# A change to a kernel

A Trainium2 kernel in raw Bass for eight cores. Each change is traced through the code before it is run; then its result is given, and at the end why.

## The inputs

From the reference program:

~~~python
D_MODEL = 1024
BATCH = 8
SEQ = 2048
DEPTH = 4
CTX_LEN = 256
GRID_W = 64
HEAD_DIM = 64
N_Q_HEADS = 8
N_KV_HEADS = 2
Q_PER_KV = N_Q_HEADS // N_KV_HEADS
ATTN_WIDTH = N_Q_HEADS * HEAD_DIM
KV_WIDTH = N_KV_HEADS * HEAD_DIM
POOL_WINDOWS = (2, 4, 8, 16)
N_POOL_GROUPS = len(POOL_WINDOWS)
POOL_WIDTH = D_MODEL - ATTN_WIDTH
POOL_GROUP_DIM = POOL_WIDTH // N_POOL_GROUPS
IN_WIDTH = ATTN_WIDTH + 2 * KV_WIDTH + POOL_WIDTH
MIX_WIDTH = ATTN_WIDTH + POOL_WIDTH
WINDOW = 128
Q_BLOCK = 128
ROPE_BASE = 10000.0
ROPE_FREQS = HEAD_DIM // 4
D_FF_DENSE = 2816
N_EXPERTS = 8
TOP_K = 2
D_FF_EXPERT = 3584
N_DENSE = (DEPTH + 1) // 2
N_MOE = DEPTH // 2
ALPHA = (2 * DEPTH) ** 0.25
BETA = (8 * DEPTH) ** -0.25
LN_EPS = 1e-6
NEG_INF = -1e30
kernel_name = "hybrid_pool_window_gqa_moe_dit"
def setup_inputs(seed: int = 0) -> dict:
    key = jax.random.key(seed)
    ks = jax.random.split(key, 24)
    nrm = jax.random.normal
    f32 = jnp.float32
    d = D_MODEL
    return {
        "x": nrm(ks[0], (BATCH, SEQ, d), f32),
        "c": nrm(ks[1], (BATCH, d), f32),
        "ctx": nrm(ks[2], (BATCH, CTX_LEN, d), f32),
        "c_ctx": nrm(ks[3], (d,), f32),
        "w_ada": nrm(ks[4], (DEPTH, d, 6 * d), f32) * (0.5 * d ** -0.5),
        "b_ada": nrm(ks[5], (DEPTH, 6 * d), f32) * 0.02,
        "w_in": nrm(ks[6], (DEPTH, d, IN_WIDTH), f32) * d ** -0.5,
        "w_pool": nrm(ks[7], (DEPTH, N_POOL_GROUPS, POOL_GROUP_DIM, POOL_GROUP_DIM), f32) * POOL_GROUP_DIM ** -0.5,
        "pool_scale": 1.0 + 0.02 * nrm(ks[8], (DEPTH, POOL_WIDTH), f32),
        "sink": 0.5 * nrm(ks[9], (DEPTH, N_Q_HEADS), f32),
        "w_out": nrm(ks[10], (DEPTH, MIX_WIDTH, d), f32) * (BETA * MIX_WIDTH ** -0.5),
        "ln_g": 1.0 + 0.02 * nrm(ks[11], (DEPTH, 2, d), f32),
        "ln_b": 0.02 * nrm(ks[12], (DEPTH, 2, d), f32),
        "dense_w1": nrm(ks[13], (N_DENSE, d, D_FF_DENSE), f32) * d ** -0.5,
        "dense_w3": nrm(ks[14], (N_DENSE, d, D_FF_DENSE), f32) * d ** -0.5,
        "dense_w2": nrm(ks[15], (N_DENSE, D_FF_DENSE, d), f32) * (BETA * D_FF_DENSE ** -0.5),
        "router": nrm(ks[16], (N_MOE, d, N_EXPERTS), f32) * d ** -0.5,
        "moe_w1": nrm(ks[17], (N_MOE, N_EXPERTS, d, D_FF_EXPERT), f32) * d ** -0.5,
        "moe_w3": nrm(ks[18], (N_MOE, N_EXPERTS, d, D_FF_EXPERT), f32) * d ** -0.5,
        "moe_w2": nrm(ks[19], (N_MOE, N_EXPERTS, D_FF_EXPERT, d), f32) * (BETA * D_FF_EXPERT ** -0.5),
    }
~~~

## The kernel

This version passes the check below. Parts that the changes do not touch are left out, as marked.

~~~python
import numpy as np
import ml_dtypes
from contextlib import ExitStack
from itertools import chain
import concourse.bass as bass
import concourse.mybir as mybir
from concourse.bass_utils import run_bass_kernel_spmd
F32 = mybir.dt.float32
BF16 = mybir.dt.bfloat16
I32 = mybir.dt.int32
U32 = mybir.dt.uint32
AF = mybir.ActivationFunctionType
ALU = mybir.AluOpType
AX = mybir.AxisListType
D = 1024
KC = 8
NLAT = 2048
NCTX = 256
T = NLAT + NCTX
DEPTH = 4
TGS = [(0, 512), (512, 512), (1024, 512), (1536, 512), (2048, 256)]
NTILE = T // 128
POOL_WINDOWS = (2, 4, 8, 16)
FC_DENSE = 22
FC_MOE = 28
NEXP = 8
ALPHA = (2 * DEPTH) ** 0.25
LN_EPS = 1e-6
# ... lines 29 to 35 stand in the diff
NRW = 6
NRX = 10
BASE = 16512
SBUF_END = 229344
STOP = None
FULLFILL = False
class Tok:
    __slots__ = ("key", "sem", "val", "clock")
    def __init__(self, key, sem, val, clock):
        self.key, self.sem, self.val, self.clock = key, sem, val, clock
class DSem:
    __slots__ = ("key", "sem", "cnt")
    def __init__(self, key, sem):
        self.key, self.sem, self.cnt = key, sem, 0
class Reg:
    __slots__ = ("name", "w", "r", "ds")
    def __init__(self, name, ds=None):
        self.name, self.w, self.r, self.ds = name, None, {}, ds
# ... lines 54 to 57 left out
def _emit(E, item, v=None):
    waits, fns, sem, inc = item
# ... lines 60 to 63 left out
    if isinstance(fns, dict):
        fns = fns[v]
    if callable(fns):
        fns = [fns]
# ... lines 68 to 70 left out
    if sem is not None:
        ins.then_inc(sem, inc)
class Sched:
# ... lines 74 to 80 left out
    def dsem(self, name):
        if name not in self.dsems:
            self.dsems[name] = DSem("d_" + name, self.es.enter_context(
                self.nc.semaphore("dsem_%s%s" % (self.tag, name))))
        return self.dsems[name]
    def _deps(self, E, R, W, skip=None):
# ... lines 87 to 101 left out
    def _waits(self, E, deps):
        out = {}
        for t in sorted(deps, key=lambda t: -t.val):
            if E.seen.get(t.key, 0) >= t.val:
                continue
            out[t.key] = (t.sem, t.val)
# ... lines 108 to 117 left out
    def op(self, en, fns, R=(), W=()):
        E = self.eng[en]
        waits = self._waits(E, self._deps(E, R, W))
        E.cnt += 1
        self._push(E, (waits, fns, E.sem, 1))
        clock = dict(E.seen)
        clock[E.name] = E.cnt
        t = Tok(E.name, E.sem, E.cnt, clock)
        for r in R:
            r.r[E.name] = t
        for w in W:
            w.w = t
            w.r = {}
        return t
    def raw(self, en, fns, R=()):
        E = self.eng[en]
        waits = self._waits(E, self._deps(E, R, ()))
        self._push(E, (waits, fns, None, 0))
    def dma(self, qn, fn, R=(), W=(), ds=None, batch=False):
        E = self.eng[qn]
        ds = ds if ds is not None else W[0].ds
        waits = self._waits(E, self._deps(E, R, W, ds.key if batch else None))
        ds.cnt += 16
        self._push(E, (waits, fn, ds.sem, 16))
        t = Tok(ds.key, ds.sem, ds.cnt, dict(E.seen))
        for r in R:
            r.r[t.key] = t
        for w in W:
            w.w = t
            w.r = {}
        return t
# ... lines 149 to 152 left out
    def all_seen(self):
        full = {E.name: E.cnt for E in self.eng.values()}
        full.update({d.key: d.cnt for d in self.dsems.values()})
        return full
class Buf:
    __slots__ = ("ap", "reg")
    def __init__(self, ap, reg):
        self.ap, self.reg = ap, reg
class Ring:
    def __init__(self, bufs):
        self.bufs, self.i = bufs, 0
    def next(self):
        b = self.bufs[self.i % len(self.bufs)]
        self.i += 1
        return b
# ... lines 168 to 170 left out
    def reg(self, lo, hi, name, ds=None):
# ... lines 172 to 192 left out
def MM(out, lhsT, rhs, st=True, sp=True):
    return lambda h: h.matmul(out, lhsT, rhs, start=st, stop=sp)
def TR(out, in_, ident):
    return lambda h: h.transpose(out, in_, ident)
def ACTF(out, in_, func, **kw):
    return lambda h: h.activation(out=out, in_=in_, func=func, **kw)
def TT(out, a, b, op):
    return lambda h: h.tensor_tensor(out=out, in0=a, in1=b, op=op)
def TS(out, a, s1, s2, op0, op1=None):
    if op1 is None:
        return lambda h: h.tensor_scalar(out=out, in0=a, scalar1=s1, scalar2=None, op0=op0)
    return lambda h: h.tensor_scalar(out=out, in0=a, scalar1=s1, scalar2=s2, op0=op0, op1=op1)
def STT(out, a, s, b, op0, op1):
    return lambda h: h.scalar_tensor_tensor(out=out, in0=a, scalar=s, in1=b, op0=op0, op1=op1)
def RED(out, in_, op, axis=None):
    return lambda h: h.tensor_reduce(out=out, in_=in_, axis=(axis or AX.X), op=op)
def RECIP(out, in_):
    return lambda h: h.reciprocal(out=out, in_=in_)
def COPY(out, in_):
    return lambda h: h.tensor_copy(out=out, in_=in_)
def MEMSET(ap, v):
    return lambda h: h.memset(ap, v)
# ... lines 215 to 218 left out
def DMA(out, in_, **kw):
    return lambda h: h.dma_start(out=out, in_=in_, **kw)
def run(gen):
    for _ in gen:
        pass
class Bufs:
    def __init__(self, items):
        self.free = [(0.0, n, b) for n, b in enumerate(items)]
        self.n = len(items)
class Ev:
    def __init__(self):
        self.t = None
def OP(*need):
    return ("op", need)
def ANY(*need):
    return ("any", need)
def GET(pool):
    return ("get", pool)
def WAIT(ev):
    return ("ev", ev)
def LAT(t):
    return ("lat", t)
SQRT, SILU = 0.301, 0.501
TABLE_OF = {SQRT: "sqrt", SILU: "silu"}
class Flow:
# ... lines 244 to 248 left out
    def put(self, pool, item):
        pool.free.append((self.t, pool.n, item))
        pool.n += 1
    def set(self, ev):
        ev.t = self.t
# ... lines 254 to 259 left out
    def run(self, gens):
        t0 = min(self.at["pe"], self.at["dve"])
        live = [[n, g, t0, None] for n, g in enumerate(gens)]
        for T in live:
            self._step(T, None)
        while live:
# ... lines 266 to 303 left out
            assert best is not None, "tasks wait for one another"
# ... lines 305 to 316 left out
def build():
# ... lines 318 to 320 left out
        return nc.dram_tensor(name, list(shape), dt, kind="ExternalInput").ap()
    def dscr(name, shape, dt=F32):
        return nc.dram_tensor(name, list(shape), dt, kind="Internal").ap()
    xin = din("xin", [T, D])
    cc_d = din("cc", [128, KC, 2])
    bada_d = din("bada", [2, DEPTH, 6 * D])
# ... lines 327 to 338 left out
    w_ada = din("w_adaT", [DEPTH, 12, 2, 128, 4 * 512])
# ... lines 340 to 350 left out
    MODD = dscr("MODD", [DEPTH, 6, 2, D])
    S = Sched(nc, es, "")
    AR = Arena()
# ... lines 354 to 359 left out
    def buf(name, shape, dt, off, dsn=None, ar=AR, sch=None):
        t, size = place(name, shape, dt, off)
        ds = (sch or S).dsem(dsn) if dsn else None
        r = ar.reg(off, off + size, name, ds) if ar is not None else Reg(name, ds)
        return Buf(t[:], r)
    def ring(name, n, shape, dt, off, dsn=None, ar=AR, sch=None):
        size = int(np.prod(shape[1:])) * (4 if dt in (F32, I32, U32) else 2)
        return Ring([buf(name, shape, dt, off + i * size, (dsn + str(i)) if dsn else None, ar, sch)
                     for i in range(n)])
    cpos = [0]
    def const(name, shape, dt):
        t, size = place(name, shape, dt, cpos[0])
        cpos[0] += (size + 31) // 32 * 32
        assert cpos[0] <= 10240
        return t[:]
    constR = Reg("const", S.dsem("const"))
    IDB = const("idb", [128, 128], BF16)
    IDF = const("idf", [128, 128], F32)
    MASK = const("mask", [128, 384], BF16)
    TRI = const("tri", [128, 256], BF16)
    EDGE = const("edge", [128, 64], F32)
    RC = const("rc", [128, 32], F32)
    PSC = const("psc", [128, DEPTH * 4], F32)
    SK = const("sk", [128, DEPTH * 8], F32)
    ROUT = const("rout", [128, 2 * KC * NEXP], F32)
    CC = const("cc", [128, KC, 2], F32)
    CCB = const("ccb", [128, KC, 2], BF16)
    MODC = const("modc", [128, DEPTH, 64], F32)
# ... lines 388 to 394 left out
    PT_ = const("ptmp", [128, 2, 6, NEXP], F32)
    DSTF = const("dstf", [128, 6, 2], F32)
    DST = [const("dst%d" % i, [128, 1], U32) for i in range(2 * NTILE)]
    GW = const("gw", [128, NTILE, 2], F32)
    CNT = const("cnt", [128, NEXP], F32)
    NIF = const("nif", [128, 2, NEXP, 4], F32)
# ... lines 401 to 406 stand in the diff
    ccR, lgR, m8R, rtR, dstR, gwR, cntR, niR = [Reg(n) for n in ("cc", "lg", "m8", "rt", "dst", "gw", "cnt", "ni")]
    modcR = [Reg("modc%d" % i) for i in range(DEPTH)]
    moddR = [[Reg("modd%d_%d" % (i, w)) for w in range(6)] for i in range(DEPTH)]
    bstR = Ring([Buf(BST[:, i], Reg("bst%d" % i)) for i in range(4)])
    SM = Ring([Buf(SMT[:, i], Reg("sm%d" % i)) for i in range(8)])
    HdR = [Reg("Hd%d" % i) for i in range(NTILE)]
    O_VEC, O_A, O_Z, O_HL, O_XN, O_DYN = 10240, 26624, 63488, 79872, 96256, 102400
    O_RW, O_TMP = 181248, 205824
    VEC = [buf("vec%d" % i, [128, D], F32, O_VEC + i * 4096, "vec%d" % i) for i in range(4)]
    At, _ = place("A", [128, KC, T], BF16, O_A)
    At = At[:]
    Ar = [[AR.reg(O_A + k * T * 2 + i * 256, O_A + k * T * 2 + (i + 1) * 256, "A%d_%d" % (k, i))
           for i in range(NTILE)] for k in range(KC)]
    def new_A_regs():
        for k in range(KC):
            for i in range(NTILE):
                lo = O_A + k * T * 2 + i * 256
                Ar[k][i] = AR.reg(lo, lo + 256, "A%d_%d" % (k, i))
    def a_regs(ks, t0, n):
        return [Ar[k][i] for k in ks for i in range(t0 // 128, (t0 + n) // 128)]
# ... lines 427 to 430 left out
    PSB = es.enter_context(nc.psum_tensor("PSB", [128, 4096], F32))
    BK = [Buf(PSB[:, i * 512:(i + 1) * 512], Reg("bk%d" % i)) for i in range(8)]
    PR = Ring(BK[:6])
    PR8 = Ring(BK)
    TRB = (BK[6], BK[7])
    first = True
    for dst, src in ((CC, cc_d), (IDB, idb_d), (IDF, idf_d), (MASK, mask_d), (TRI, tri_d), (EDGE, edge_d),
                     (RC, rc_d), (PSC, psc_d), (SK, sink_d), (ROUT, rout_d)):
# ... lines 439 to 444 stand in the diff
                buf("bad", [128, 512], F32, O_TMP + 4096, "bad"))
    def ada_load(B, l, c):
        wb = B[0].next()
        for hf in range(2):
            S.dma("pool", DMA(wb.ap[:, hf * 4:(hf + 1) * 4, :].rearrange("p k n -> p (k n)"), w_ada[l, c, hf]),
                  W=[wb.reg], batch=True)
        return wb
    def ada_step(B, l, c, wb, PR):
        which, half = c // 2, c % 2
        bad = B[2]
        S.dma("sp", DMA(bad.ap[0:2, :], bada_d[:, l, c * 512:(c + 1) * 512]), W=[bad.reg])
        pb = PR.next()
        S.op("pe", [MM(pb.ap[0:2, :], CCB[:, k, :], wb.ap[:, k, :], k == 0, k == KC - 1) for k in range(KC)],
             R=[wb.reg, ccR], W=[pb.reg])
        rw = B[1].next()
        if which in (1, 4):
# ... lines 461 to 464 left out
        if which in (0, 1, 3, 4):
            wi = (0, 1, 3, 4).index(which)
# ... lines 467 to 477 left out
    def ada_gen(items, pr):
        B = ada_bufs()
        loads = []
        n = len(items)
        for j in range(min(3, n)):
            loads.append(ada_load(B, *items[j]))
        for j in range(n):
            ada_step(B, items[j][0], items[j][1], loads[j], pr)
            if j + 3 < n:
                loads.append(ada_load(B, *items[j + 3]))
            yield
# ... lines 489 to 492 left out
        last = (l == DEPTH - 1 and sub == 1)
        which = 2 if sub == 0 else 5
# ... lines 495 to 503 left out
    F = Flow()
# ... lines 505 to 508 left out
        for hf in range(2):
# ... lines 510 to 519 left out
    class Bnd:
        def __init__(self, l, sub, src, nxt, P, route=None, start=None):
# ... lines 522 to 644 left out
        def route_tile(self, i, s, z, zp, mv):
# ... lines 646 to 678 left out
            F.put(P["XF"], xf)
            yield OP(("dve", 0.2))
            S.op("dve", COPY(LG[:, i, :], lb.ap[:, 0:NEXP]), R=[lb.reg], W=[lgR])
            F.put(P["LG"], lb)
            rt["xb"][i] = xb
            F.set(self.done[i])
# ... lines 685 to 691 stand in the diff
        src = zt.ap.unsqueeze(1).to_broadcast([128, 3, D])
        for e in range(NEXP):
# ... lines 694 to 700 stand in the diff
        toks = [old.w] if old.w is not None else []
        for k, t in old.r.items():
            toks.extend(t if k == "*" else [t])
        base.r["*"] = toks
        new.r["*"] = []
        XY[which] = new
# ... lines 707 to 719 left out
        P = z_rings()
# ... lines 721 to 744 left out
        for kk in range(2):
# ... lines 746 to 758 left out
        for kk in range(2):
# ... lines 760 to 806 left out
        items, E.cap = E.cap, outer
# ... lines 808 to 822 left out
    def moe_prefetch(S_, l, n_ar):
        RW = ring("rw", NRW, [128, 2, KC, 128], BF16, O_RW, "rw", n_ar, S_)
# ... lines 825 to 830 left out
    def moe_pass(S_, p, l, XdR, n_ar, pre=None):
# ... lines 832 to 836 left out
        E, ESP = S_.eng["pe"], S_.eng["sp"]
# ... lines 838 to 840 left out
        aet, _ = place("ae", [128, KC, CAP], BF16, 137216)
# ... lines 842 to 845 left out
        AEr = [Reg("ae%d" % g, S_.dsem("ae%d" % g)) for g in range(3)]
# ... lines 847 to 850 left out
        G = [mk("g", [128, CAP], BF16, o) for o in goff]
# ... lines 852 to 986 left out
        st = {"l": l, "i": l // 2, "W2": [], "n13": 3 * FC_DENSE}
# ... lines 988 to 1018 left out
        for ev in need:
# ... lines 1020 to 1024 left out
        wb = st["wb"][j]
        t0 = g * 768 + sub * 384
# ... lines 1027 to 1046 left out
        for hf in range(2):
# ... lines 1048 to 1052 left out
        for ev in evs:
# ... lines 1054 to 1058 left out
    def mixer_weights(l, st=None):
        st = {} if st is None else st
# ... lines 1061 to 1065 left out
        return st
    def mixer_alloc(st):
        l = st["l"]
        for j in range(12, 17):
            st["W"].append(buf("win", [128, KC, 128], BF16, 102400 + (j - 12) * 2048, "wuv"))
            S.dma("pool", DMA(st["W"][j].ap.rearrange("p k n -> p (k n)"), w_inx[l, j]), W=[st["W"][j].reg], batch=True)
# ... lines 1072 to 1078 stand in the diff
        st["TMP"] = Bufs([(tm[0], tm[1])])
    def in_proj_tasks(st, P, ready):
        l = st["l"]
        last = (l == DEPTH - 1)
        out = []
        for g in range(len(TGS)):
            t0, n = TGS[g]
# ... lines 1086 to 1091 left out
        return out
    def in_proj_unit(st, P, g, c, need):
        for ev in need:
            yield WAIT(ev)
        yield WAIT(st["ready"])
        t0, n = TGS[g]
# ... lines 1098 to 1104 stand in the diff
                    for k in range(KC)], R=st["wqkR"] + ar, W=[pa.reg])
        if g == 4:
            yield OP(("act", 0.4))
            S.op("act", ACTF(dst.ap, pa.ap[:, :n], AF.Copy, scale=qs), R=[pa.reg], W=[dst.reg])
            F.put(P["G1"], (pa, pb))
            return
# ... lines 1111 to 1121 left out
    def v_unit(st, P, i, need):
        for ev in need:
            yield WAIT(ev)
        yield WAIT(st["ready"])
        pb, p2 = yield GET(P["G1"])
        yield OP(("pe", 0.5))
# ... lines 1128 to 1311 stand in the diff
        for j in range(4):
            S.dma("pool", DMA(st["WO"][j].ap, w_out[l, j * 256:(j + 1) * 256, :].rearrange("(a p) n -> p a n", p=128)),
                  W=[st["WO"][j].reg], batch=True)
    def out_proj(st, i, bs):
        for hf in range(2):
            S.op("pe", [MM(bs[hf].ap, At[:, k, i * 128:(i + 1) * 128],
# ... lines 1318 to 1324 left out
    run(ada_gen([(0, c) for c in range(4)], PR))
    rest = [(0, c) for c in range(4, 12)] + [(1, c) for c in range(12)]
    mx = mixer_weights(0)
# ... lines 1328 to 1330 left out
    P = psum_pools(z_rings(), 0, 2, 2)
    bnd = Bnd(0, 0, None, (0, 0), P)
    tiles = bnd.tasks(range(NTILE))
    F.run(tiles + in_proj_tasks(mx, P, bnd.done))
    for l in range(DEPTH):
        last = (l == DEPTH - 1)
        moe = l % 2 == 1
# ... lines 1338 to 1355 stand in the diff
        op = ("psum", lambda i, bs, mx=mx: out_proj(mx, i, bs), 3.6, lambda i: [])
        if not moe:
            P = psum_pools(z_rings(), 0, 3, 1)
            P["OP"] = P["G1"]
            ff = dense_begin(l)
            b0 = Bnd(l, 0, op, (l, 1), P)
            t0 = b0.tasks(range(nt))
            free, vec, fin = Ev(), Ev(), Ev()
# ... lines 1364 to 1368 left out
            tasks = list(t0)
# ... lines 1370 to 1385 left out
            mx = nx
        else:
# ... lines 1388 to 1390 left out
            tasks = b0.tasks(range(nt))
# ... lines 1392 to 1395 left out
                before = after
            F.run(tasks)
            route_end(rt)
            YdR = moe_pass(S, 0, l, rt["XdR"], AR, pre)
            overflow(l, rt["XdR"])
            VEC[:] = [buf("vec%d" % j, [128, D], F32, O_VEC + j * 4096, "vec%d" % j) for j in range(4)]
            vec_loads(l, 1)
            new_A_regs()
            P = psum_pools(z_rings(), 0, 2, 2)
            GA = ring("ga", 2, [128, D], F32, 144896, "ga").bufs
            GB = ring("gb", 2, [128, D], F32, 153088, "gb").bufs
            P["GA"] = Bufs([(GA[0], GB[0]), (GA[1], GB[1])])
            def gather(i, y2, YdR=YdR):
                for kk, b in enumerate(y2):
                    dst = DST[2 * i + kk]
                    S.dma("pool", lambda h, b=b, dst=dst: h.indirect_dma_start(
                        out=b.ap, out_offset=None, in_=Yd, in_offset=bass.IndirectOffsetOnAxis(dst, 0)),
                        R=[YdR, dstR], W=[b.reg])
                return y2
            if not last:
                mx = mixer_weights(l + 1)
# ... lines 1417 to 1420 left out
                tiles = bnd.tasks(range(nt))
# ... lines 1422 to 1425 left out
    for d in S.dsems.values():
        if d.key.startswith("d_z"):
            S.eng["sp"].h.wait_ge(d.sem, d.cnt)
# ... lines 1429 to 1431 left out
def _host_consts():
# ... lines 1433 to 1437 left out
    for p in range(128):
        d = p % 64
        blk = d // 16
        pos = row if blk < 2 else col
        ang = pos * freqs[d % 16]
        tabs[p, 0] = np.cos(ang)
        tabs[p, 1] = np.sin(ang) * (-1.0 if blk % 2 == 0 else 1.0)
# ... lines 1445 to 1452 stand in the diff
        for tt in range(hw):
            edge[:, gi, 0, tt] = 1.0 / (tt + hw)
        for ii in range(hw - 1):
            edge[:, gi, 1, ii] = 1.0 / (w - 1 - ii)
    tri = np.zeros((128, 256), np.float32)
    tri[:, 0:128] = (qi < j).astype(np.float32)
# ... lines 1459 to 1464 left out
    return dict(
        tabs=tabs,
        mask=mask.astype(ml_dtypes.bfloat16),
# ... lines 1468 to 1471 left out
        edge=edge.reshape(128, 64),
# ... lines 1473 to 1482 left out
    for kvg in range(2):
# ... lines 1484 to 1488 left out
    c_ = np.ascontiguousarray
# ... lines 1490 to 1500 left out
    wi = f(inp["w_in"])[:, :, _win_cols()].reshape(DEPTH, KC, 128, 17, 128)
# ... lines 1502 to 1526 left out
~~~

## The check

Each version is built for the chip and then run in the instruction-level simulator with its race detector on. The run must end, and the outputs must be finite and agree with the reference within bounds. A version can fail by a data race, a semaphore race, a deadlock, NaN or inf, wrong values, a read of memory that it has not written, or a refusal by the build. The simulator fills memory that was never written with NaN and refuses most reads of bytes that still belong to an earlier tile. The race detector takes semaphore waits and drains, with what follows from them, as order. Queue order serves between TensorE's matmuls and transposes, except in the row-tile case below; on another engine it does not order a compute instruction's write after an earlier compute instruction's read, whatever the distance. It also counts as data races, when nothing orders them, two engines on one PSUM bank and 32-partition quadrant, reads included; two matmuls from different row tiles of one tiling mode into one bank and quadrant; and two Pool instructions in which different Q7 cores both read or both write the same 16 partitions, the cores being counted from each operand's start partition. A wait on an engine's compute instruction covers its earlier compute instructions. Most reads of SBUF or PSUM bytes last written under another tensor's name are refused, padding included.

## Change 1, to the kernel above

~~~diff
--- before.py
+++ after.py
@@ -29,7 +29,7 @@
 LP = 2336
 ULAT = 8
 UCTX = 2072
-MASKNEG = -240000.0
+MASKBIG = 240000.0
 CAP = 1152
 REGION = 2 * CAP
 EGROUPS = [(0, 384), (384, 512), (896, 256)]
@@ -401,6 +401,7 @@
     NI = const("ni", [128, 2, NEXP, 4], I32)
     FLF = const("flf", [128, 2], F32)
     FLI = const("fli", [128, 2], I32)
+    NEG1 = const("neg1", [128, 128], F32)
     BST = const("bst", [128, 4, 12], F32)
     MV = const("mv", [128, 8, 4], F32)
     SMT = const("small", [128, 8, 4], F32)
@@ -439,6 +440,8 @@
         S.dma("sp", DMA(dst, src), W=[constR], batch=True)
     for b in BK:
         S.op("dve", MEMSET(b.ap, 0.0), W=[b.reg])
+    neg1R = Reg("neg1")
+    S.op("pool", MEMSET(NEG1, -1.0), W=[neg1R])
     S.op("act", ACTF(CCB, CC, AF.Silu), R=[constR], W=[ccR])
     def ada_bufs():
         return (ring("wa", 3, [128, KC, 512], BF16, O_RW, "wa"), ring("rows", 2, [128, 512], F32, O_TMP, "rows"),
@@ -685,7 +688,7 @@
     XY = {"x": Reg("Xd"), "y": Reg("Yd")}
     def fill_rows(which):
         dt = BF16 if which == "x" else F32
-        zt = buf("zero", [128, D], dt, O_XN, "zero")
+        zt = buf("zero", [128, D], dt, 102400, "zero")
         S.op("pool", MEMSET(zt.ap, 0.0), W=[zt.reg])
         lo, hi = (0, CAP if not FULLFILL else REGION) if which == "x" else (0, REGION)
         dst = Xd if which == "x" else Yd
@@ -694,7 +697,8 @@
             for r in range(e * REGION + lo, e * REGION + hi, 384):
                 S.dma("sp", DMA(dst[r:r + 384, :].rearrange("(j p) d -> p j d", p=128), src),
                       R=[zt.reg], W=[XY[which]], ds=zt.reg.ds, batch=True)
-                yield
+                yield LAT(5.0)
+                yield OP(("sp", 0.1))
     def epoch(which, name):
         old = XY[which]
         base, new = Reg(name + "b"), Reg(name)
@@ -1072,7 +1076,10 @@
         st["wuvR"] = [w.reg for w in st["W"][12:]]
         st["Q"] = [[buf("Q", [128, n], BF16, 112640 + c * T * 2 + t0 * 2) for t0, n in TGS] for c in range(4)]
         st["K"] = [[buf("K", [128, n], BF16, 131072 + c * T * 2 + t0 * 2) for t0, n in TGS] for c in range(2)]
-        st["V"] = [buf("V", [128, 128], BF16, 140288 + i * 256) for i in range(NTILE)]
+        st["VT"] = buf("V", [128, NTILE, 130], BF16, 140288)
+        st["V"] = [Buf(st["VT"].ap[:, i, :], Reg("V%d" % i)) for i in range(NTILE)]
+        ones = st["VT"].ap.rearrange("p t (g d) -> p (t g) d", g=2)[:, :, 64:65]
+        S.op("pool", MEMSET(ones, 1.0), W=[st["VT"].reg] + [v.reg for v in st["V"]])
         st["TAB"] = buf("TAB", [128, 2, NLAT], F32, 163584, "tab")
         S.dma("sp", DMA(st["TAB"].ap, tabs_d), W=[st["TAB"].reg])
         tm = ring("tmp", 2, [128, 512], F32, O_TMP).bufs
@@ -1098,7 +1105,7 @@
         W, TAB = st["W"], st["TAB"]
         ar = a_regs(range(KC), t0, n)
         dst = st["Q"][c][g] if c < 4 else st["K"][c - 4][g]
-        qs = 0.125 if c < 4 else 1.0
+        qs = -0.125 if c < 4 else 1.0
         pa, pb = yield GET(P["G1"])
         yield OP(("pe", 1.9 if g < 4 else 1.0))
         S.op("pe", [MM(pa.ap[:, :n], W[c].ap[:, k, :], At[:, k, t0:t0 + n], k == 0, k == KC - 1)
@@ -1128,184 +1135,306 @@
         S.op("pe", [MM(pb.ap[:, 0:128], At[:, k, i * 128:(i + 1) * 128], st["W"][16].ap[:, k, :], k == 0, k == KC - 1)
                     for k in range(KC)], R=st["wuvR"] + [Ar[k][i] for k in range(KC)], W=[pb.reg])
         yield OP(("act", 0.3))
-        S.op("act", ACTF(st["V"][i].ap, pb.ap[:, 0:128], AF.Copy), R=[pb.reg], W=[st["V"][i].reg])
+        S.op("act", ACTF(st["V"][i].ap.rearrange("p (g d) -> p g d", g=2)[:, :, 0:64],
+                         pb.ap[:, 0:128].rearrange("p (g d) -> p g d", g=2), AF.Copy),
+             R=[pb.reg, st["VT"].reg], W=[st["V"][i].reg])
         F.put(P["G1"], (pb, p2))
-    def pool_run(st):
+    def ada_tasks(items, P):
+        B = ada_bufs()
+        P["WA"] = Bufs(B[0].bufs)
+        return [ada_task(B, l, c, P) for l, c in items]
+    def ada_task(B, l, c, P):
+        which, half = c // 2, c % 2
+        bad = B[2]
+        wb = yield GET(P["WA"])
+        yield OP(("pool", 1.1))
+        for hf in range(2):
+            S.dma("pool", DMA(wb.ap[:, hf * 4:(hf + 1) * 4, :].rearrange("p k n -> p (k n)"), w_ada[l, c, hf]),
+                  W=[wb.reg], batch=True)
+        yield LAT(14.0)
+        b = yield GET(P["X"])
+        yield OP(("pe", 2.6))
+        S.dma("sp", DMA(bad.ap[0:2, :], bada_d[:, l, c * 512:(c + 1) * 512]), W=[bad.reg])
+        S.op("pe", [MM(b.ap[0:2, :], CCB[:, k, :], wb.ap[:, k, :], k == 0, k == KC - 1) for k in range(KC)],
+             R=[wb.reg, ccR], W=[b.reg])
+        F.put(P["WA"], wb)
+        rw = B[1].next()
+        yield LAT(1.0)
+        yield OP(("dve", 0.65))
+        if which in (1, 4):
+            S.op("dve", STT(rw.ap[0:2, :], b.ap[0:2, :], 1.0, bad.ap[0:2, :], ALU.add, ALU.add),
+                 R=[b.reg, bad.reg], W=[rw.reg])
+        else:
+            S.op("dve", TT(rw.ap[0:2, :], b.ap[0:2, :], bad.ap[0:2, :], ALU.add), R=[b.reg, bad.reg], W=[rw.reg])
+        if which >= 2:
+            S.dma("sp", DMA(MODD[l, which, :, half * 512:(half + 1) * 512], rw.ap[0:2, :]),
+                  R=[rw.reg], W=[moddR[l][which]] if half == 0 else [], ds=rw.reg.ds)
+            t = rw.reg.r[rw.reg.ds.key]
+            moddR[l][which].r.setdefault("*", [])
+            moddR[l][which].r["*"] = moddR[l][which].r["*"] + [t]
+        if which in (0, 1, 3, 4):
+            wi = (0, 1, 3, 4).index(which)
+            yield OP(("pe", 0.4))
+            S.op("pe", [MM(b.ap[:, j * 2:j * 2 + 2], rw.ap[0:2, j * 128:(j + 1) * 128], IDF[0:2, 0:2])
+                        for j in range(4)], R=[rw.reg, constR], W=[b.reg])
+            o = wi * 16 + half * 8
+            yield OP(("dve", 0.2))
+            S.op("dve", COPY(MODC[:, l, o:o + 8], b.ap[:, 0:8]), R=[b.reg], W=[modcR[l]])
+        F.put(P["X"], b)
+    def mixer_tasks(st, ada, fill):
         l = st["l"]
         last = (l == DEPTH - 1)
-        GO = range(4) if last else range(5)
+        nqb = 16 if last else NTILE
+        ngo = 4 if last else 5
+        P = {"SC": Bufs([(BK[0], BK[1]), (BK[2], BK[3])]), "PT": Bufs([BK[4], BK[5]]),
+             "OB": Bufs([BK[6]]), "X": Bufs([BK[7]])}
+        o = 145472
+        P["P"] = Bufs([buf("p", [128, 640], BF16, o + j * 1280) for j in range(4)])
+        P["PS"] = Bufs([buf("pt", [128, 640], BF16, o + (4 + j) * 1280) for j in range(5)])
+        o += 9 * 1280
+        P["ON"] = Bufs([buf("on", [128, 512], BF16, o + j * 1024) for j in range(4)])
+        o += 4096
+        gsm = [buf("gs", [128, 16], F32, o + j * 64) for j in range(6)]
+        gmr = [[Reg("gm%d_%d" % (j, k)) for k in range(4)] for j in range(6)]
+        for j in range(6):
+            for r in gmr[j]:
+                r.r["*"] = list(gsm[j].reg.r.get("*", []))
+        ev = {"u": [Ev() for _ in range(5)], "ug": [Ev() for _ in range(4)], "d": [Ev() for _ in range(4)],
+              "qb": [Ev() for _ in range(NTILE)]}
+        ucount = [0] * 4
+        Us = [buf("U", [128, LP], F32, O_Z + j * 9344) for j in range(4)]
+        Sw = buf("Sw", [128, LP], F32, O_VEC)
+        Dd = buf("Dd", [128, T], BF16, O_VEC + 9344)
+        WPt = buf("wp", [128, 4, 128], BF16, O_VEC + 13952, "wp")
+        TMPS = buf("edge", [128, 32], F32, O_VEC + 14976)
         LPE = (ULAT + NLAT + 8) if last else LP
         seqs = ((ULAT, 0, NLAT),) if last else ((ULAT, 0, NLAT), (UCTX, NLAT, NCTX))
         pads = ((0, ULAT), (ULAT + NLAT, LPE)) if last else ((0, ULAT), (ULAT + NLAT, UCTX), (UCTX + NCTX, LP))
-        Us = [buf("U", [128, LP], F32, 144896), buf("U", [128, LP], F32, 154240)]
-        U2 = buf("U", [128, LP], F32, 163584)
-        U3 = buf("U", [128, LP], F32, 195200)
-        Us += [U2, U3]
-        Dd = buf("Dd", [128, T], BF16, O_RW)
-        Sw = buf("Sw", [128, LP], F32, O_RW + 4608)
-        WPt = buf("wp", [128, 4, 128], BF16, 172928, "wp")
-        TMPS = buf("edge", [128, 32], F32, 174080)
         S.dma("pool", DMA(WPt.ap, w_pool[l].rearrange("g d e -> d g e")), W=[WPt.reg])
-        def proj(gi):
-            Up = Us[gi]
+        UR = [[Reg("u%d_%d" % (gi, g)) for g in range(5)] for gi in range(4)]
+        for gi in range(4):
             for lo, hi in pads:
-                S.op("dve", MEMSET(Up.ap[:, lo:hi], 0.0), W=[Up.reg])
-            for g in GO:
-                t0, n = TGS[g]
-                pb = PR.next()
-                S.op("pe", [MM(pb.ap[:, :n], st["W"][12 + gi].ap[:, k, :], At[:, k, t0:t0 + n], k == 0, k == KC - 1)
-                            for k in range(KC)], R=st["wuvR"] + a_regs(range(KC), t0, n), W=[pb.reg])
-                u0 = ULAT + t0 if g < 4 else UCTX
-                S.op("act", ACTF(Up.ap[:, u0:u0 + n], pb.ap[:, :n], AF.Copy), R=[pb.reg], W=[Up.reg])
-        def diff(gi):
-            w = POOL_WINDOWS[gi]
-            hw = w // 2
-            Up = Us[gi]
-            S.op("dve", TT(Sw.ap[:, 0:LPE - 1], Up.ap[:, 0:LPE - 1], Up.ap[:, 1:LPE], ALU.add), R=[Up.reg], W=[Sw.reg])
-            sh, ext = 2, LPE - 1
-            while sh < w:
-                ext -= sh
-                S.op("dve", TT(Sw.ap[:, 0:ext], Sw.ap[:, 0:ext], Sw.ap[:, sh:sh + ext], ALU.add), R=[Sw.reg], W=[Sw.reg])
-                sh *= 2
-            for bu, bd, n in seqs:
-                S.op("dve", STT(Dd.ap[:, bd:bd + n], Sw.ap[:, bu - hw:bu - hw + n], 1.0 / w,
-                                Up.ap[:, bu:bu + n], ALU.mult, ALU.subtract), R=[Sw.reg, Up.reg], W=[Dd.reg])
-                e0 = (gi * 2 + 0) * 8
-                S.op("dve", TT(TMPS.ap[:, 0:hw], Sw.ap[:, bu - hw:bu], EDGE[:, e0:e0 + hw], ALU.mult),
-                     R=[Sw.reg, constR], W=[TMPS.reg])
-                S.op("dve", TT(Dd.ap[:, bd:bd + hw], TMPS.ap[:, 0:hw], Up.ap[:, bu:bu + hw], ALU.subtract),
-                     R=[TMPS.reg, Up.reg], W=[Dd.reg])
-                if hw > 1:
-                    e1 = (gi * 2 + 1) * 8
-                    c0 = n - hw + 1
-                    S.op("dve", TT(TMPS.ap[:, 8:8 + hw - 1], Sw.ap[:, bu + c0 - hw:bu + n - hw],
-                                   EDGE[:, e1:e1 + hw - 1], ALU.mult), R=[Sw.reg, constR], W=[TMPS.reg])
-                    S.op("dve", TT(Dd.ap[:, bd + c0:bd + n], TMPS.ap[:, 8:8 + hw - 1], Up.ap[:, bu + c0:bu + n],
-                                   ALU.subtract), R=[TMPS.reg, Up.reg], W=[Dd.reg])
-        def mix(gi):
-            for g in GO:
-                t0, n = TGS[g]
-                pb = PR.next()
-                S.op("pe", MM(pb.ap[:, :n], WPt.ap[:, gi, :], Dd.ap[:, t0:t0 + n]), R=[WPt.reg, Dd.reg], W=[pb.reg])
-                S.op("act", ACTF(At[:, 4 + gi, t0:t0 + n], pb.ap[:, :n], AF.Identity,
-                                 scale=PSC[:, l * 4 + gi:l * 4 + gi + 1]), R=[pb.reg, constR], W=a_regs([4 + gi], t0, n))
-        for gi in range(4):
-            proj(gi)
-        for gi in range(4):
-            diff(gi)
-            mix(gi)
-    def attention(st, side=None, every=6):
-        l = st["l"]
-        last = (l == DEPTH - 1)
-        nqb = 16 if last else NTILE
-        Q, K, V = st["Q"], st["K"], st["V"]
-        PF = [buf("pf", [128, 640], F32, 144896 + j * 2560) for j in range(2)]
-        PN = [buf("pn", [128, 640], BF16, 150016 + j * 1280) for j in range(3)]
-        PTs = [buf("pt", [128, 640], BF16, 153856 + j * 1280) for j in range(3)]
-        SC = [(PSB[:, j * 1024:(j + 1) * 1024], [BK[2 * j].reg, BK[2 * j + 1].reg]) for j in range(2)]
-        PTP = [BK[4], BK[5]]
-        OB = [BK[6], BK[7]]
-        pairs = [(lc, qb, hh) for lc in range(4) for qb in range(nqb) for hh in range(2)]
-        info = {}
-        def kcols(kb):
-            return K[0]
-        def kap(kvg, p0, a, b):
-            out = []
-            while a < b:
-                g = min(a // 512, 4)
-                t0, n = TGS[g]
-                e = min(b, t0 + n)
-                out.append((K[kvg][g].ap[p0:p0 + 64, a - t0:e - t0], K[kvg][g].reg, a, e))
-                a = e
-            return out
-        def stage1(pi):
-            lc, qb, hh = pairs[pi]
-            kvg = lc // 2
-            head = lc * 2 + hh
-            p0 = hh * 64
-            sc, scr = SC[pi % 2]
+                S.op("pool", MEMSET(Us[gi].ap[:, lo:hi], 0.0), W=[Us[gi].reg])
+            for r in UR[gi]:
+                r.w = Us[gi].reg.w
+                r.r["*"] = list(Us[gi].reg.r.get("*", []))
+        def u_unit(g, h):
+            t0, n = TGS[g]
+            sc = yield GET(P["SC"])
+            u0 = ULAT + t0 if g < 4 else UCTX
+            yield OP(("pe", 3.7 if g < 4 else 1.9))
+            for q in range(2):
+                gi = 2 * h + q
+                S.op("pe", [MM(sc[q].ap[:, :n], st["W"][12 + gi].ap[:, k, :], At[:, k, t0:t0 + n], k == 0, k == KC - 1)
+                            for k in range(KC)], R=st["wuvR"] + a_regs(range(KC), t0, n), W=[sc[q].reg])
+            if h == 1:
+                F.set(ev["u"][g])
+            for q in range(2):
+                gi = 2 * h + q
+                e = yield ANY(("act", 0.56), ("dve", 0.62))
+                dst = Us[gi].ap[:, u0:u0 + n]
+                S.op(e, ACTF(dst, sc[q].ap[:, :n], AF.Copy) if e == "act" else COPY(dst, sc[q].ap[:, :n]),
+                     R=[sc[q].reg], W=[UR[gi][g]])
+                ucount[gi] += 1
+                if ucount[gi] == ngo:
+                    F.set(ev["ug"][gi])
+            F.put(P["SC"], sc)
+        def pool_diff():
+            for gi in range(4):
+                w = POOL_WINDOWS[gi]
+                hw = w // 2
+                Up = Us[gi]
+                ur = [Up.reg] + UR[gi]
+                yield WAIT(ev["ug"][gi])
+                yield OP(("pool", 5.4))
+                S.op("pool", TT(Sw.ap[:, 0:LPE - 1], Up.ap[:, 0:LPE - 1], Up.ap[:, 1:LPE], ALU.add), R=ur, W=[Sw.reg])
+                sh, ext = 2, LPE - 1
+                while sh < w:
+                    ext -= sh
+                    yield OP(("pool", 5.4))
+                    S.op("pool", TT(Sw.ap[:, 0:ext], Sw.ap[:, 0:ext], Sw.ap[:, sh:sh + ext], ALU.add),
+                         R=[Sw.reg], W=[Sw.reg])
+                    sh *= 2
+                yield OP(("dve", 2.8))
+                for bu, bd, n in seqs:
+                    S.op("dve", STT(Dd.ap[:, bd:bd + n], Sw.ap[:, bu - hw:bu - hw + n], 1.0 / w,
+                                    Up.ap[:, bu:bu + n], ALU.mult, ALU.subtract), R=[Sw.reg] + ur, W=[Dd.reg])
+                yield OP(("pool", 1.5))
+                for bu, bd, n in seqs:
+                    e0 = (gi * 2 + 0) * 8
+                    S.op("pool", TT(TMPS.ap[:, 0:hw], Sw.ap[:, bu - hw:bu], EDGE[:, e0:e0 + hw], ALU.mult),
+                         R=[Sw.reg, constR], W=[TMPS.reg])
+                    S.op("pool", TT(Dd.ap[:, bd:bd + hw], TMPS.ap[:, 0:hw], Up.ap[:, bu:bu + hw], ALU.subtract),
+                         R=[TMPS.reg] + ur, W=[Dd.reg])
+                    if hw > 1:
+                        e1 = (gi * 2 + 1) * 8
+                        c0 = n - hw + 1
+                        S.op("pool", TT(TMPS.ap[:, 8:8 + hw - 1], Sw.ap[:, bu + c0 - hw:bu + n - hw],
+                                        EDGE[:, e1:e1 + hw - 1], ALU.mult), R=[Sw.reg, constR], W=[TMPS.reg])
+                        S.op("pool", TT(Dd.ap[:, bd + c0:bd + n], TMPS.ap[:, 8:8 + hw - 1], Up.ap[:, bu + c0:bu + n],
+                                        ALU.subtract), R=[TMPS.reg] + ur, W=[Dd.reg])
+                for e_ in ev["u"][:ngo]:
+                    yield WAIT(e_)
+                for g in range(ngo):
+                    t0, n = TGS[g]
+                    b = yield GET(P["X"])
+                    yield OP(("pe", 0.4))
+                    S.op("pe", MM(b.ap[:, :n], WPt.ap[:, gi, :], Dd.ap[:, t0:t0 + n]), R=[WPt.reg, Dd.reg], W=[b.reg])
+                    yield OP(("act", 0.56))
+                    S.op("act", ACTF(At[:, 4 + gi, t0:t0 + n], b.ap[:, :n], AF.Identity,
+                                     scale=PSC[:, l * 4 + gi:l * 4 + gi + 1]), R=[b.reg, constR],
+                         W=a_regs([4 + gi], t0, n))
+                    F.put(P["X"], b)
+                F.set(ev["d"][gi])
+        groups = {}
+        def blocks(qb):
+            if qb >= 16:
+                return []
+            return list(range(max(qb - 1, 0), min(qb + 1, 15) + 1))
+        def pair(qb, kvg, j):
+            G = groups[qb, kvg]
+            head = kvg * 4 + j
+            lc, p0 = head // 2, (head % 2) * 64
             gq = min(qb // 4, 4)
-            t0 = TGS[gq][0]
-            Qb = Q[lc][gq]
-            Qh = Qb.ap[p0:p0 + 64, qb * 128 - t0:(qb + 1) * 128 - t0]
-            if qb >= 16:
-                kb0, kb1, nb = 0, -1, 0
-            else:
-                kb0, kb1 = max(qb - 1, 0), min(qb + 1, 15)
-                nb = (kb1 - kb0 + 1) * 128
-            lo = 512 - nb
-            fns, kregs = [], []
+            Qb = st["Q"][lc][gq]
+            q0 = qb * 128 - TGS[gq][0]
+            Qh = Qb.ap[p0:p0 + 64, q0:q0 + 128]
+            kb = blocks(qb)
+            nb = len(kb) * 128
+            nk, lo = nb + 256, 512 - nb
+            tiles = kb + [16, 17]
+            gs, gm = gsm[G["i"]], gmr[G["i"]][j]
+            sc = yield GET(P["SC"])
+            yield OP(("pe", 0.75))
+            sap = PSB[:, 0:1024] if sc[0] is BK[0] else PSB[:, 1024:2048]
+            fns, regs = [], [Qb.reg, constR, neg1R]
             if nb:
                 mm_ = []
-                if kb0 == qb - 1:
+                if kb[0] == qb - 1:
                     mm_.append((lo, 0))
-                if kb1 == qb + 1:
+                if kb[-1] == qb + 1:
                     mm_.append((512 - 128, 256))
-                segs = kap(kvg, p0, kb0 * 128, (kb1 + 1) * 128)
-                for ii, (kk, kr, a, b) in enumerate(segs):
-                    o = lo + a - kb0 * 128
-                    fns.append(MM(sc[:, o:o + b - a], Qh, kk, ii == 0, False))
-                    kregs.append(kr)
+                a, end, first = kb[0] * 128, (kb[-1] + 1) * 128, True
+                while a < end:
+                    g = a // 512
+                    e_ = min(end, (g + 1) * 512)
+                    Kb = st["K"][kvg][g]
+                    oc = lo + a - kb[0] * 128
+                    fns.append(MM(sap[:, oc:oc + e_ - a], Qh, Kb.ap[p0:p0 + 64, a - g * 512:e_ - g * 512], first, False))
+                    regs.append(Kb.reg)
+                    a, first = e_, False
                 for ii, (c_, mo) in enumerate(mm_):
-                    fns.append(MM(sc[:, c_:c_ + 128], IDB, MASK[:, mo:mo + 128], False, ii == len(mm_) - 1))
-            fns.append(MM(sc[:, 512:768], Qh, K[kvg][4].ap[p0:p0 + 64, :], True, True))
-            kregs.append(K[kvg][4].reg)
-            S.op("pe", fns, R=[Qb.reg, constR] + kregs, W=scr)
-            sm = SM.next()
-            skh = SK[:, l * 8 + head:l * 8 + head + 1]
-            nk = nb + 256
-            S.op("dve", RED(sm.ap[:, 0:1], sc[:, lo:768], ALU.max), R=scr, W=[sm.reg])
-            S.op("dve", TS(sm.ap[:, 1:2], sm.ap[:, 0:1], skh, -1.0, ALU.max, ALU.mult), R=[sm.reg, constR], W=[sm.reg])
-            pf = PF[pi % 2]
-            S.op("act", ACTF(pf.ap[:, 0:nk], sc[:, lo:768], AF.Exp, bias=sm.ap[:, 1:2], accum_out=sm.ap[:, 2:3]),
-                 R=scr + [sm.reg], W=[pf.reg, sm.reg])
-            sm2 = SM.next()
-            S.op("act", ACTF(sm2.ap[:, 0:1], skh, AF.Exp, bias=sm.ap[:, 1:2]), R=[sm.reg, constR], W=[sm2.reg])
-            info[pi] = (nk, nb, kb0, kb1, sm, sm2)
-        def stage1b(pi):
-            nk, nb, kb0, kb1, sm, sm2 = info[pi]
-            pf = PF[pi % 2]
-            S.op("dve", TT(sm2.ap[:, 1:2], sm2.ap[:, 0:1], sm.ap[:, 2:3], ALU.add), R=[sm.reg, sm2.reg], W=[sm2.reg])
-            S.op("dve", RECIP(sm2.ap[:, 3:4], sm2.ap[:, 1:2]), R=[sm2.reg], W=[sm2.reg])
-            pn = PN[pi % 3]
-            S.op("dve", TS(pn.ap[:, 0:nk], pf.ap[:, 0:nk], sm2.ap[:, 3:4], None, ALU.mult),
-                 R=[pf.reg, sm2.reg], W=[pn.reg])
-        def stage2(pi):
-            nk, nb, kb0, kb1 = info[pi][:4]
-            pn, ptp, pt = PN[pi % 3], PTP[pi % 2], PTs[pi % 3]
-            pv = ptp.ap.bitcast(BF16)
-            S.op("pe", [TR(pv[:, jb * 128:(jb + 1) * 128], pn.ap[:, jb * 128:(jb + 1) * 128], IDB)
-                        for jb in range(nk // 128)], R=[pn.reg, constR], W=[ptp.reg])
-            S.op("act", ACTF(pt.ap[:, 0:nk], pv[:, 0:nk], AF.Copy), R=[ptp.reg], W=[pt.reg])
-        def stage3(pi):
-            lc, qb, hh = pairs[pi]
-            kvg = lc // 2
-            nk, nb, kb0, kb1 = info[pi][:4]
-            p0 = hh * 64
-            pt = PTs[pi % 3]
-            ob = OB[(pi // 2) % 2]
-            tiles = (list(range(kb0, kb1 + 1)) if nb else []) + [16, 17]
-            S.op("pe", [MM(ob.ap[p0:p0 + 64, 0:128], V[tiles[jb]].ap[:, kvg * 64:(kvg + 1) * 64],
-                           pt.ap[:, jb * 128:(jb + 1) * 128], jb == 0, jb == len(tiles) - 1)
+                    fns.append(MM(sap[:, c_:c_ + 128], IDB, MASK[:, mo:mo + 128], False, ii == len(mm_) - 1))
+            fns.append(MM(sap[:, 512:768], Qh, st["K"][kvg][4].ap[p0:p0 + 64, :]))
+            regs.append(st["K"][kvg][4].reg)
+            sk = l * 8 + head
+            fns.append(MM(sap[:, 768:769], NEG1[0:1, :], SK[0:1, sk:sk + 1]))
+            S.op("pe", fns, R=regs, W=[b.reg for b in sc])
+            yield OP(("dve", 0.78))
+            S.op("dve", RED(gs.ap[:, j:j + 1], sap[:, lo:769], ALU.min), R=[b.reg for b in sc], W=[gm])
+            G["m"] += 1
+            if G["m"] == 4:
+                F.set(G["mev"])
+            pb = yield GET(P["P"])
+            yield OP(("act", 0.78))
+            S.op("act", ACTF(pb.ap[:, 0:nk], sap[:, lo:768], AF.Exp, bias=gs.ap[:, j:j + 1], scale=-1.0),
+                 R=[b.reg for b in sc] + [gm], W=[pb.reg])
+            F.put(P["SC"], sc)
+            tb = yield GET(P["PT"])
+            yield OP(("pe", 0.42))
+            tv = tb.ap.bitcast(BF16)
+            S.op("pe", [TR(tv[:, jb * 128:(jb + 1) * 128], pb.ap[:, jb * 128:(jb + 1) * 128], IDB)
+                        for jb in range(nk // 128)], R=[pb.reg, constR], W=[tb.reg])
+            F.put(P["P"], pb)
+            ps = yield GET(P["PS"])
+            e = yield ANY(("act", 0.7), ("dve", 0.7))
+            S.op(e, ACTF(ps.ap[:, 0:nk], tv[:, 0:nk], AF.Copy) if e == "act" else COPY(ps.ap[:, 0:nk], tv[:, 0:nk]),
+                 R=[tb.reg], W=[ps.reg])
+            F.put(P["PT"], tb)
+            if j == 0:
+                G["ob"] = yield GET(P["OB"])
+                F.set(G["oev"])
+            else:
+                yield WAIT(G["oev"])
+            ob = G["ob"]
+            yield OP(("pe", 0.42))
+            S.op("pe", [MM(ob.ap[:, j * 65:(j + 1) * 65], ps.ap[:, jb * 128:(jb + 1) * 128],
+                           st["V"][tiles[jb]].ap[:, kvg * 65:(kvg + 1) * 65], jb == 0, jb == len(tiles) - 1)
                         for jb in range(len(tiles))],
-                 R=[pt.reg] + [V[i].reg for i in tiles], W=[ob.reg])
-            if hh == 1:
-                S.op("act", ACTF(At[:, lc, qb * 128:(qb + 1) * 128], ob.ap[:, 0:128], AF.Copy),
-                     R=[ob.reg], W=[Ar[lc][qb]])
-        n = len(pairs)
-        for step in range(n + 3):
-            if step < n:
-                stage1(step)
-            if 0 <= step - 1 < n:
-                stage1b(step - 1)
-            if 0 <= step - 2 < n:
-                stage2(step - 2)
-            if 0 <= step - 3 < n:
-                stage3(step - 3)
-            if side is not None and step % every == every - 1:
-                next(side, None)
-        if side is not None:
-            run(side)
+                 R=[ps.reg, st["VT"].reg] + [st["V"][i].reg for i in tiles], W=[ob.reg])
+            F.put(P["PS"], ps)
+            G["n"] += 1
+            if G["n"] == 4:
+                F.set(G["ev"])
+        def group(qb, kvg):
+            G = groups[qb, kvg]
+            gs, gm = gsm[G["i"]], gmr[G["i"]]
+            sk = l * 8 + kvg * 4
+            yield WAIT(G["mev"])
+            yield OP(("dve", 0.2))
+            S.op("dve", TT(gs.ap[:, 4:8], gs.ap[:, 0:4], SK[:, sk:sk + 4], ALU.add), R=gm + [constR], W=[gs.reg])
+            yield OP(("act", 0.25))
+            S.op("act", ACTF(gs.ap[:, 8:12], gs.ap[:, 4:8], AF.Exp), R=[gs.reg], W=[gs.reg])
+            yield WAIT(G["ev"])
+            if kvg == 0:
+                groups[qb]["on"] = yield GET(P["ON"])
+                F.set(groups[qb]["ev"])
+            else:
+                yield WAIT(groups[qb]["ev"])
+            on, ob = groups[qb]["on"], G["ob"]
+            yield OP(("dve", 1.0))
+            ov = ob.ap[:, 0:260].rearrange("p (h d) -> p h d", h=4)
+            S.op("dve", TT(gs.ap[:, 12:16], ov[:, :, 64], gs.ap[:, 8:12], ALU.add), R=[ob.reg, gs.reg], W=[gs.reg])
+            S.op("dve", RECIP(gs.ap[:, 12:16], gs.ap[:, 12:16]), R=[gs.reg], W=[gs.reg])
+            S.op("dve", TT(on.ap[:, kvg * 256:(kvg + 1) * 256].rearrange("p (h d) -> p h d", h=4), ov[:, :, 0:64],
+                           gs.ap[:, 12:16].unsqueeze(2).to_broadcast([128, 4, 64]), ALU.mult),
+                 R=[ob.reg, gs.reg], W=[on.reg])
+            F.put(P["OB"], ob)
+            groups[qb]["n"] += 1
+            if groups[qb]["n"] < 2:
+                return
+            yield WAIT(ev["u"][min(qb // 4, 4)])
+            b = yield GET(P["X"])
+            yield OP(("pe", 0.35))
+            bv = b.ap.bitcast(BF16)
+            S.op("pe", [TR(bv[:, c * 128:(c + 1) * 128], on.ap[:, c * 128:(c + 1) * 128], IDB) for c in range(4)],
+                 R=[on.reg, constR], W=[b.reg])
+            F.put(P["ON"], on)
+            e = yield ANY(("act", 0.56), ("dve", 0.6))
+            dst = At[:, 0:4, qb * 128:(qb + 1) * 128]
+            sv = bv[:, 0:512].rearrange("p (c n) -> p c n", c=4)
+            S.op(e, ACTF(dst, sv, AF.Copy) if e == "act" else COPY(dst, sv), R=[b.reg], W=[Ar[c][qb] for c in range(4)])
+            F.put(P["X"], b)
+            F.set(ev["qb"][qb])
+        def filler():
+            for e_ in ev["u"][:ngo]:
+                yield WAIT(e_)
+            yield OP(("sp", 0.1))
+            yield from fill_rows(fill)
+        units = [u_unit(g, h) for g in range(ngo) for h in range(2)]
+        order = list(range(nqb)) if last else [16, 17] + list(range(16))
+        tasks = units[0:2]
+        nu = 2
+        i = 0
+        for qb in order:
+            groups[qb] = {"n": 0, "ev": Ev()}
+            for kvg in range(2):
+                groups[qb, kvg] = {"i": i % 6, "m": 0, "n": 0, "mev": Ev(), "ev": Ev(), "oev": Ev()}
+                i += 1
+                tasks.append(group(qb, kvg))
+                for j in range(4):
+                    tasks.append(pair(qb, kvg, j))
+                    if j in (1, 3) and nu < len(units):
+                        tasks.append(units[nu])
+                        nu += 1
+        if nu < len(units):
+            tasks += units[nu:]
+        tasks.append(pool_diff())
+        if ada:
+            tasks += ada_tasks(ada, P)
+        if fill is not None:
+            tasks.append(filler())
+        return tasks
     def wout_load(st):
         l = st["l"]
         st["WO"] = [buf("wout", [128, 2, D], BF16, 163584 + j * 4096, "wout") for j in range(4)]
@@ -1338,18 +1467,14 @@
         nt = 16 if last else NTILE
         if STOP == "proj":
             return nc
-        pool_run(mx)
         wout_load(mx)
-        AB = Ring(BK[4:6])
+        ada, fill = [], None
         if l == 0:
-            side = chain(ada_gen(rest, AB), fill_rows("x"))
-        elif l == 1:
-            side = chain(ada_gen([(2, c) for c in range(12)], AB), fill_rows("y"))
-        elif l == 2:
-            side = ada_gen([(3, c) for c in range(12)], AB)
-        else:
-            side = None
-        attention(mx, side, 6 if l == 0 else 8)
+            ada, fill = rest, "x"
+        elif l < DEPTH - 1:
+            ada, fill = [(l + 1, c) for c in range(12)], ("y" if l == 1 else None)
+        F.run(mixer_tasks(mx, ada, fill))
+        VEC[:] = [buf("vec%d" % j, [128, D], F32, O_VEC + j * 4096, "vec%d" % j) for j in range(4)]
         if STOP == "attn":
             return nc
         vec_loads(l, 0)
@@ -1445,8 +1570,8 @@
     qi = np.arange(128)[:, None]
     j = np.arange(128)[None, :]
     mask = np.zeros((128, 384), np.float32)
-    mask[:, 0:128] = np.where(j >= qi, 0.0, MASKNEG)
-    mask[:, 256:384] = np.where(j <= qi, 0.0, MASKNEG)
+    mask[:, 0:128] = np.where(j >= qi, 0.0, MASKBIG)
+    mask[:, 256:384] = np.where(j <= qi, 0.0, MASKBIG)
     edge = np.zeros((128, 4, 2, 8), np.float32)
     for gi, w in enumerate(POOL_WINDOWS):
         hw = w // 2
~~~

### Trace

1. Hunks in diff order.
- Constants: `MASKNEG` becomes `MASKBIG = 240000.0`. `NEG1` [128,128] F32 adds 512 bytes of constants and gets a Pool memset.
- `fill_rows`: the zero tile moves from `O_XN` to 102400, and its yields change.
- `mixer_alloc`: 18 separate V tiles of 128 columns become one `VT` [128, 18, 130] BF16 at 140288, with a Pool memset of the ones columns.
- `in_proj_unit`: the Q scale becomes -0.125.
- `v_unit`: writes 2×64 columns with a step of 65.
- `pool_run` and `attention` become `mixer_tasks`. It uses BK[0..7], U at `O_Z`, Sw/Dd/wp/edge in the `O_VEC` area, and P/PS/ON/gs from 145472.
- Main loop: `F.run(mixer_tasks(...))`, then VEC is remade.
- Host: mask sign.

2. Signs. Q carries -0.125, so PSUM holds -s. The mask adds +240000, and column 768 receives -1·sink. `RED(..., ALU.min)` over `sap[:, lo:769]` gives -max. `Exp` with `scale=-1.0` and bias -max gives exp(s - max). The group adds sink to -max and exponentiates it, then adds that to column 64 of `ob`, the row sum. The algebra agrees.

3. Score banks. For qb=5, kb=[4,5,6], nb=384 and lo=128. Keys 512..896 lie in K group 1, one segment with start True; then two masks accumulate at columns 128 and 384. For qb=4, keys 384..768 split at 512. The second segment has start False, finds its bits cleared by the first and overwrites. For qb=16, lo=512 and only the second bank is written. In that bank the sink matmul's start clears bits, but nothing accumulates there afterwards. This holds.

4. Does the sink matmul collide with an odd head's score matmul? For odd heads K=64 starts at partition 64, while `NEG1[0:1, :]` has K=1 at partition 0. The collision rule concerns different row tiles of one tiling mode. A 64-row tile and a one-row operand (a 32-row tile) are different modes. No fault is established here.

5. Output bank. Heads write `ob` columns 0..64, 65..129, 130..194 and 195..259. Each head's accumulation is one list in one `S.op`, so groups do not interleave. A later start clears bits, and the PSUM page of the Trainium skill says data stays. The division waits on `G["ev"]` and `ob.reg`. Sound.

6. Mixer space. U is 4×9344 from 63488, ending at 100864, below 102400. Sw is 10240..19584, Dd ends at 24192, wp at 25216 and edge at 25344, below `O_A`=26624. P and PS take 145472..156992, ON ends at 161088 and gs at 161472, below TAB's 163584. The ada rings sit at 181248..211968. The zero tile at 102400 overlays win 12 and 13; `filler` waits for all `ev["u"]` before allocating it, so the arena can inherit the W readers. The constants' total cannot be formed because lines 388 to 394 are hidden.

7. Statistic registers. `RED` writes `gm`, while `Exp` and the group's TT read it; reuse after six groups waits for those readers. `gs.reg` covers columns 4..15. Fine.

8. U and Sw. Every `ur` list includes `Up.reg` and all five `UR[gi]`. Pool's repeated Sw adds carry R and W on Sw. At rows 4..7 are written only after every `ev["u"]` that the layer needs. Rows 0..3 wait for the u units of the same token group. All the regs match.

9. VT's size: 18·130·2 = 4680 bytes, so it covers 140288..144968. The old V used 18·256 = 4608 and ended at 144896. Who owns 144896..144968? The MoE branch has `GA = ring("ga", 2, [128, D], F32, 144896, "ga").bufs`, unchanged by the diff. GA[0] covers 144896..148992, an overlap of 72 bytes.

10. Which bytes are those? Tile 17 starts at 17·260 = 4420 and its kv group 1 at 4550. Its 65 columns run to 4680. Offsets 4608..4680 are columns 29..64 of that group, including the ones column at address 144966. That is the upper half of fp32 element 17 of GA[0].

11. Are both alive together? At l=1 GA is created first, then `mx = mixer_weights(l + 1)`. The next lines (1417 to 1420) are hidden. The printed first layer shows the pattern `F.run(tiles + in_proj_tasks(mx, P, bnd.done))`, where projections start as tiles finish. `in_proj_unit` and `v_unit` need the allocated Q/K/V and wait on `bnd.done`, while the same boundary still gathers later tiles through GA. The old layout, with GA starting exactly where V ended and GB finishing at 161280 below TAB, fits that coexistence.

12. Could registers order them? `buf` calls `AR.reg` at creation. VT, made after GA, can inherit GA's accesses so far. GA's Reg was made earlier, and nothing printed adds VT's memset to it. The gather has `R=[YdR, dstR], W=[b.reg]`, so it carries no wait on the memset of `ones`. The new V regs are plain `Reg("V%d")` and give GA nothing either.

13. First trips at l=1. Pool issues the ones memset, writing 144966..144968. Then tile 0's gather, a DMA issued from Pool, writes GA[0] including those two bytes. Pool's queue position is not a completion signal for the memset, and no semaphore wait stands between the two writes: an unordered write pair. Tile 2 reuses GA[0], and so on.

14. If that pair were held ordered, the bytes end as gathered data. `v_unit` rewrites only columns 0..63 of each group, never column 64. The layer-2 `pair` with kvg=1 reads `V[17]` columns 65..129 for every query block, so it reads a byte pair last written as GA. That is a refused read, or else a wrong denominator. Both come later than the gather.

15. Remaining places. The VEC remake follows the mixer run. `F.run` could stall on the single OB buffer with five PS buffers, but the scheduler's selection is hidden and no cycle is shown. The ada row tokens go through `moddR`'s "*" list in the old style.

16. Weighing: layers 0 and 1 show no fault. The MoE boundary after layer 1 makes VT and GA[0] share 72 bytes with no dependency from GA to VT. Met first is the ones memset against the gather's write, forecast as a data race. The foreign-byte read in layer 2's attention ranks second. The main uncertainty is the hidden placement of the allocation at lines 1417 to 1420.

Verdict before the run: it fails with a data race (chance of passing: 8 in 100).

### Result

The version failed with a data race.

~~~text
RaceCondition: Single-core race (core 0)
WRITE(ga_495_98743) without proper synchronization with prior op WRITE(V_546_98817) which is Pool instruction #728, but this WRITE is only synchronized with Pool instructions through #360. The current op is SDMA packets on SWDGE queue 0 (qPoolDynamic) engines 0,1,2,3,4,5,6,7,8,9,10,11,12,13,14,15 (#582 on engine 0).
Prior Instruction I-98818 :  PL Memset out=[dt.bfloat16@V_546_98817_set+64:[[2340, 128], [65, 36]]] mode=Const constant=16256  update:S[sem_pool]++1
Current Instruction I-98834 :  PL DMACopy out=[dt.float32@ga_495_98743_set:[[1024, 128], [1, 1024]]] in=[dt.float32@Yd_set:[[1024, 18432], [1, 1024]], dt.uint32@dst0_22_64_set:[[1, 128], [1, 1]], R[Pool_last_index]] queue=qPoolDynamic mode=Copy oob_is_err=True cce_op=AluOpType.bypass single_packet=False ant_dge_precooked=False  update:S[dsem_ga0]+=16
~~~

## Trying a fix

Step 13 found it: prior Pool #728 is the ones memset on `V_546_98817`, whose last element touches 144966; the current write, `ga_495_98743`, waits on Pool only through #360. `GA` must start after 144968, as shortening `VT` would remove the ones columns; `GB` shifts along.

~~~diff
--- before.py
+++ after.py
@@ -1528,6 +1528,6 @@
             new_A_regs()
             P = psum_pools(z_rings(), 0, 2, 2)
-            GA = ring("ga", 2, [128, D], F32, 144896, "ga").bufs
-            GB = ring("gb", 2, [128, D], F32, 153088, "gb").bufs
+            GA = ring("ga", 2, [128, D], F32, 145024, "ga").bufs
+            GB = ring("gb", 2, [128, D], F32, 153216, "gb").bufs
             P["GA"] = Bufs([(GA[0], GB[0]), (GA[1], GB[1])])
             def gather(i, y2, YdR=YdR):
~~~

`VT` ends at 144968; `GA` now takes 145024..153216 and `GB` 153216..161408, below `TAB` at 163584. The gathers and the V tiles share no byte, which also removes the foreign read in layer 2's attention. The new risk is a left-out buffer between 161280 and 161408; likely none is live there. Mixers 0 and 1 emit the same pattern as the later ones, but a fault first met in layers 2 or 3 could still show. Chance of passing: 80 in 100.

The patched version passed the check.

The run confirms the patch, though not on a chip: with `GA` at 145024 and `GB` ending at 161408, neither ring shares a byte with `VT`. It cures the fault without adding a wait, and `VT` keeps its ones columns. No buffer between 161280 and 161408 caused a failure, a point that rested on left-out lines. The forecast's "the same pattern as the later ones" is too broad: layer 3 has `nqb = 16` and `ngo = 4`.

## Why change 1 failed

Buffers live together need disjoint bytes. A tile placed later can inherit an earlier buffer's accesses; nothing printed carries the order back. Before the change, V ended exactly at GA's start.

On a chip, whichever write lands last spoils the other's data. The Trainium skill's DMA page gives the completion semaphore as the order for dependent DMAs, but a wait would not restore lost bytes. Not run on a chip.

The trace in hindsight. The forecast was right, by the right cause. Step 9 decided it with the 72-byte overlap; steps 10 and 13 named the pair that the race report printed. The recounts of 4680, 144968 and 144966 hold. Steps 11 and 12 rested on left-out lines, the allocation after `mixer_weights(l + 1)` and the body of `AR.reg`. The result bears them out this far: the memset precedes the gather and no wait covers it. Step 6 is too broad in one point: in layer 0 the zero tile is BF16 and overlays win 12 alone. The later damage in step 14 was not reported in the failing run; it has the same cause, and the patched version has no shared bytes to bring it about. Its pass also settles the doubts in steps 4 and 15 for the check, though not for a chip.

To carry over. When a change makes a fixed-offset tile larger, recompute its end and compare it with every buffer that holds a byte between the old end and the new one, including ones in unchanged code that are allocated earlier and still in use.
